# A change to a kernel

A Trainium2 kernel in Tile. Each change is traced through the code before it is run; then its result is given, and at the end why.

## The inputs

From the reference program:

~~~python
D_MODEL = 1024
BATCH = 1
SEQ = 256
DEPTH = 2
CTX_LEN = 256
GRID_W = 64
HEAD_DIM = 64
ROPE_BASE = 10000.0
Q_BLOCK = 128
EPS = 1e-6
N_MOD = 9
N_BRANCH = 4
BRANCH_W = D_MODEL // 2
A_Q_HEADS = BRANCH_W // HEAD_DIM
A_KV_HEADS = 2
A_GROUP = A_Q_HEADS // A_KV_HEADS
B_CH = BRANCH_W
CONV_W = 31
C_HEADS = BRANCH_W // (2 * HEAD_DIM)
C_V_DIM = 2 * HEAD_DIM
D_GROUPS = 4
D_GROUP_CH = BRANCH_W // D_GROUPS
D_FF = 256 * ((8 * D_MODEL // 3 + 255) // 256)
ATTN_SCALE = HEAD_DIM ** -0.5
IN_SIZES = (A_Q_HEADS * HEAD_DIM, A_KV_HEADS * HEAD_DIM, A_KV_HEADS * HEAD_DIM,
            2 * B_CH,
            C_HEADS * 2 * HEAD_DIM, C_HEADS * 2 * HEAD_DIM, C_HEADS * C_V_DIM,
            D_GROUPS * D_GROUP_CH,
            N_BRANCH * D_MODEL)
IN_COLS = sum(IN_SIZES)
kernel_name = 'hybrid_prefix_dit_block'
_drawn_inputs = setup_inputs
def setup_inputs(seed: int = 0) -> dict:
    key = jax.random.key(seed)
    ks = jax.random.split(key, 21)
    def nrm(k, shape, scale):
        return jax.random.normal(k, shape, jnp.float32) * scale
    return {
        'x': nrm(ks[0], (BATCH, SEQ, D_MODEL), 1.0),
        'c': nrm(ks[1], (BATCH, D_MODEL), 1.0),
        'ctx': nrm(ks[2], (BATCH, CTX_LEN, D_MODEL), 1.0),
        'c_ctx': nrm(ks[3], (D_MODEL,), 1.0),
        'ada_w': nrm(ks[4], (DEPTH, D_MODEL, N_MOD * D_MODEL), 0.5 * D_MODEL ** -0.5),
        'ada_b': nrm(ks[5], (DEPTH, N_MOD * D_MODEL), 0.01),
        'norm_g': 1.0 + nrm(ks[6], (DEPTH, 3, D_MODEL), 0.02),
        'ffn_w1': nrm(ks[7], (DEPTH, 2, D_MODEL, D_FF), D_MODEL ** -0.5),
        'ffn_w3': nrm(ks[8], (DEPTH, 2, D_MODEL, D_FF), D_MODEL ** -0.5),
        'ffn_w2': nrm(ks[9], (DEPTH, 2, D_FF, D_MODEL), D_FF ** -0.5),
        'w_in': nrm(ks[10], (DEPTH, D_MODEL, IN_COLS), D_MODEL ** -0.5),
        'qk_norm_a': 1.0 + nrm(ks[11], (DEPTH, 2, HEAD_DIM), 0.02),
        'conv_w': nrm(ks[12], (DEPTH, CONV_W, B_CH), CONV_W ** -0.5),
        'conv_b': nrm(ks[13], (DEPTH, B_CH), 0.01),
        'conv_ln_g': 1.0 + nrm(ks[14], (DEPTH, B_CH), 0.02),
        'conv_ln_b': nrm(ks[15], (DEPTH, B_CH), 0.01),
        'diff_lam': nrm(ks[16], (DEPTH, 4, HEAD_DIM), 0.1),
        'diff_subln_g': 1.0 + nrm(ks[17], (DEPTH, C_V_DIM), 0.02),
        'w_branch': nrm(ks[18], (DEPTH, N_BRANCH, BRANCH_W, D_MODEL), BRANCH_W ** -0.5),
        'w_out': nrm(ks[19], (DEPTH, D_MODEL, D_MODEL), D_MODEL ** -0.5),
        'final_g': 1.0 + nrm(ks[20], (D_MODEL,), 0.02),
    }
def setup_inputs(seed=0):
    import zlib
    import numpy as np
    out = dict(_drawn_inputs(seed))
    spreads = {}
    factors = {'ada_b': 3.831,
     'norm_g': 6.366,
     'qk_norm_a': 8.0,
     'conv_b': 30.493,
     'conv_ln_g': 31.728,
     'conv_ln_b': 60.013,
     'diff_lam': 3.535,
     'diff_subln_g': 27.154,
     'final_g': 8.793}
    for name, (base, spread) in spreads.items():
        noise = np.random.default_rng([zlib.crc32(name.encode()), seed]).standard_normal(out[name].shape)
        drawn = base * np.exp(spread * noise) if base else spread * noise
        out[name] = jnp.asarray(drawn.astype(out[name].dtype))
    for name, factor in factors.items():
        out[name] = (out[name] * factor).astype(out[name].dtype)
    return out
~~~

## The kernel

This version passes the check below. Parts that the changes do not touch are left out, as marked.

~~~python
import math
from contextlib import ExitStack
import numpy as np
import concourse.bacc as bacc
import concourse.bass as bass
import concourse.tile as tile
from concourse import mybir
from concourse.bass_utils import run_bass_kernel_spmd
F32 = mybir.dt.float32
F32R = mybir.dt.float32r
AF = mybir.ActivationFunctionType
ALU = mybir.AluOpType
AX = mybir.AxisListType
E = mybir.EngineType
PSUM = bass.MemoryType.PSUM
L, D, FF = 2, 1024, 2816
DB, FB = D // 128, FF // 128
T = 256
EPS = 1e-6
A_Q, A_K, A_V, B_A, B_G, C_Q, C_K, C_V, D_U, GATE = (
    0, 512, 640, 768, 1280, 1792, 2304, 2816, 3328, 3840)
TAPS = 31
PAD = 15
LAT, CTX, ALL = slice(0, T), slice(T, 2 * T), slice(0, 2 * T)
N_CHUNKS = L * ((2 * 3 * DB * FB + DB * 62 + 16 * DB + 64) // 8 + 72)
def a_cols(j):
    return np.concatenate([np.arange(64 * j, 64 * j + 64), np.arange(256 + 64 * j, 256 + 64 * j + 64)])
SMALL = {}
# ... lines 29 to 36 left out
N_SMALL = _at + 24
CONSTS = {}
# ... lines 39 to 43 left out
N_CONST = _at
EARLY = CONSTS["cos"][0]
def constants():
    out = np.zeros((128, N_CONST), np.float32)
    def put(name, a):
        o, w = CONSTS[name]
        out[:, o:o + w] = a
# ... lines 51 to 55 left out
    ang = np.tile(np.concatenate([row, row, col, col], axis=1).T, (2, 1))
# ... lines 57 to 69 left out
    return out
def spread(main, *sides):
    total, at = sum(c for c, _ in main), 0.0
    done = [0] * len(sides)
    for c, step in main:
        step()
        at += c
        for i, side in enumerate(sides):
            upto = min(len(side), int(len(side) * at / total + 1e-6))
            for f in side[done[i]:upto]:
                f()
            done[i] = upto
def stepped(steps, costs):
    return [(c, lambda: next(steps)) for c in costs]
class Chunk:
    def __init__(self, hi, lo):
        self.hi, self.lo = hi, lo
    def __getitem__(self, k):
        return self.hi[:, k], self.lo[:, k]
    def wide(self, k):
        return tuple(t[:, k:k + 4].rearrange("p a b -> p (a b)") for t in (self.hi, self.lo))
class Build:
    def __init__(self, nc, tc, es, d):
        self.nc, self.tc, self.d = nc, tc, d
        self.order = []
        self.after = self.region = None
        pool = lambda name, **kw: es.enter_context(tc.tile_pool(name=name, **kw))
        self.fix = pool("fix", bufs=1)
        self.wp = pool("wp", bufs=3)
        self.tmp = pool("tmp", bufs=2)
        self.ps = pool("ps", bufs=1, space=PSUM)
        self.dram = pool("dram", bufs=1, space=bass.MemoryType.DRAM)
        f = self.fix
        self.small = f.tile([128, N_SMALL], F32, name="small")
        self.const = f.tile([128, EARLY], F32, name="const")
        self.h = f.tile([128, DB, 2 * T], F32, name="h")
        self.nh = f.tile([128, DB, 2 * T], F32R, name="nh")
        self.nl = f.tile([128, DB, 2 * T], F32R, name="nl")
        self.st = f.tile([128, DB, 32], F32, name="st")
        self.mod = [f.tile([128, 72, 2], F32, name=f"mod{l}") for l in range(L)]
        self.eps = f.tile([128, 1], F32, name="eps")
        self.zero = f.tile([128, 1], F32, name="zero")
    def sm(self, *key):
        o, w = SMALL[key if len(key) > 1 else key[0]]
        return self.small[:, o:o + w]
    def cst(self, name):
        o, w = CONSTS[name]
        return self.const[:, o:o + w] if o < EARLY else self.late[:, o - EARLY:o - EARLY + w]
    def temp(self, name, n=512):
        return self.tmp.tile([128, n], F32, tag="t", name=name, bufs=4)
    def held(self, name, n=512):
        return self.tmp.tile([128, n], F32, tag="held", name=name, bufs=2)
    def acc(self, name):
        return self.ps.tile([128, 512], F32, tag="acc", name=name, bufs=2)
    def pair(self, name):
        return self.ps.tile([128, 512], F32, tag="pair", name=name, bufs=2)
    def aux(self, name):
        return self.ps.tile([128, 512], F32, tag="aux", name=name, bufs=4)
    def raw(self, desc, pool=None, tag="raw", bufs=3):
        i = len(self.order)
        self.order.append(desc)
        r = (pool or self.wp).tile([128, 1024], F32, tag=tag, name=f"{tag}{i}", bufs=bufs)
        with self.tc.high_priority():
            self.nc.sync.dma_start(out=r, in_=self.d["wst"][i])
        return r
    def cut(self, r, low="vector", pool=None, bufs=3):
        i = len(self.order)
        with self.tc.high_priority():
            hi, lo = ((pool or self.wp).tile([128, 8, 128], F32R, tag=n, name=f"{n}{i}", bufs=bufs) for n in ("hi", "lo"))
            hv, lv = (t.rearrange("p a b -> p (a b)") for t in (hi, lo))
            self.nc.scalar.activation(out=hv, in_=r, func=AF.Copy)
            getattr(self.nc, low).tensor_tensor(out=lv, in0=r, in1=hv.bitcast(F32), op=ALU.subtract)
        return Chunk(hi, lo)
    def chunk(self, desc):
        return self.cut(self.raw(desc))
    def columns(self, name, idx, cols):
        return [(name, idx, np.arange(128 * k, 128 * k + 128), cols) for k in range(8)]
    def column(self, name, idx, cols):
        return self.chunk(self.columns(name, idx, cols))
    def mm3(self, out, w, x, start, stop):
        mm = self.nc.tensor.matmul
        mm(out, w[0], x[0], start=start, stop=False)
        mm(out, w[0], x[1], start=False, stop=False)
        mm(out, w[1], x[0], start=False, stop=stop)
    def split(self, hi, lo, src, scale=1.0):
        nc = self.nc
        nc.scalar.activation(out=hi, in_=src, func=AF.Copy, scale=scale)
        if scale == 1.0:
            nc.vector.tensor_tensor(out=lo, in0=src, in1=hi.bitcast(F32), op=ALU.subtract)
        else:
            nc.vector.scalar_tensor_tensor(out=lo, in0=src, scalar=scale, in1=hi.bitcast(F32), op0=ALU.mult,
                                           op1=ALU.subtract)
    def n(self, k, cols):
        return self.nh[:, k, cols], self.nl[:, k, cols]
    def start(self, pool):
        nc, d = self.nc, self.d
        nc.sync.dma_start(out=self.small, in_=d["small"])
        for cols in (LAT, CTX):
            nc.sync.dma_start(out=self.h[:, :, cols], in_=d["h0"][:, :, cols])
        nc.sync.dma_start(out=self.const, in_=d["const"][:, 0:EARLY])
        raw, columns, banks = [], [], {}
        first = [(f"p{n}_{i}", f"ffn_w{n}", i) for i in (0, 1) for n in (1, 3)]
        for b in range(DB):
            i = len(self.order)
            self.order += [[("ada_w", (0,), np.arange(128 * k, 128 * k + 128),
                             np.concatenate([m * D + 128 * b + 32 * g + np.arange(32) for g in range(4) for m in (0, 1)]))
                            for k in range(4 * c, 4 * c + 4)] for c in (0, 1)]
            raw.append(pool.tile([128, DB, 256], F32, tag="adaraw", name=f"adaraw{b}", bufs=DB))
            with self.tc.high_priority():
                nc.sync.dma_start(out=raw[b].rearrange("p (c k) f -> p c (k f)", c=2),
                                  in_=d["wst"][i:i + 2].rearrange("c p f -> p c f"))
            if b < len(first):
                key, name, i = first[b]
                columns.append(self.raw(self.columns(name, (0, 0), np.arange(128 * i, 128 * i + 128))))
        nc.vector.memset(self.eps, EPS)
        nc.vector.memset(self.zero, 0.0)
        nc.vector.memset(self.st, 0.0)
        nc.scalar.activation(out=self.st[:, :, 0:2], in_=self.sm("cond").rearrange("p (k s) -> p k s", s=2),
                             func=AF.Silu)
        ssum = self.held("ssum")
        for cols in (LAT, CTX):
            q = pool.tile([128, DB, T], F32, tag="q", name=f"q{cols.start}", bufs=1)
# ... lines 192 to 195 left out
        for b in range(DB + 1):
            if b < DB:
                ps = self.aux(f"ada0{b}")
                for k in range(DB):
                    for g in range(4):
                        nc.tensor.matmul(ps[32 * g:32 * g + 32, 0:64], self.st[:, k, :],
                                         raw[b][:, k, 64 * g:64 * g + 64], start=k == 0, stop=k == DB - 1)
                if b == 0:
                    r = turn()
                    parts = [self.norm_parts(0, 0, s, r[:, c]) for s, c in enumerate((LAT, CTX))]
                t = self.temp(f"adat0{b}", 64)
                nc.vector.transpose(out=t, in_=ps[:, 0:64])
                for m in (0, 1):
                    self.modulated(0, m, t[:, 32 * m:32 * m + 2].unsqueeze(1), slice(b, b + 1))
                for part in zip(*parts):
                    for f in part:
                        f(b)
            for i in range(min(b, len(first))):
                key = first[i][0]
                if i not in banks:
                    banks[i] = (self.acc, self.pair)[i % 2](key)
                for k in range(done[i], b):
                    self.mm3(banks[i], columns[i][k], self.n(k, ALL), k == 0, k == DB - 1)
                done[i] = b
            if b < len(first):
                columns[b] = self.cut(columns[b], pool=pool, bufs=4)
        self.early = {first[i][0]: banks[i] for i in banks}
        c = pool.tile([128, 2, D], F32, tag="q", name="condrow", bufs=1)
        nc.sync.dma_start(out=c, in_=d["cond"])
        nc.scalar.activation(out=c, in_=c, func=AF.Silu)
        self.cond = self.dram.tile([128, 2, D], F32, name="cond", tag="cond", bufs=1)
        nc.sync.dma_start(out=self.cond, in_=c)
    def ada(self, l, m, pool):
        nc = self.nc
        raw, st = [], {}
        def load(k):
            raw.append(self.raw([("ada_w", (l,), np.arange(128 * k, 128 * k + 128),
                                  (m * D + 32 * g + (np.arange(DB) * 128)[:, None] + np.arange(32)[None, :]).ravel())
                                 for g in range(4)], pool, "adaraw", DB - 1))
        def step(k):
            if k == 0:
                st["ps"] = self.aux(f"ada{l}{m}")
            elif k == 1:
                load(DB - 1)
            for g in range(4):
                nc.tensor.matmul(st["ps"][32 * g:32 * g + 32, 0:256], self.st[:, k, :], raw[k][:, 256 * g:256 * g + 256],
                                 start=k == 0, stop=k == DB - 1)
            if k == DB - 1:
                t = self.temp(f"adat{l}{m}", 256)
                nc.vector.transpose(out=t, in_=st["ps"][:, 0:256])
                self.modulated(l, m, t.rearrange("p (b r) -> p b r", r=32)[:, :, 0:2])
        for k in range(DB - 1):
            load(k)
        return [lambda k=k: step(k) for k in range(DB)]
    def ada_rows(self, l, ms, pool):
        nc = self.nc
        c = pool.tile([128, 2, D], F32, name="condrow")
        nc.sync.dma_start(out=c, in_=self.cond)
        def step(m, b):
            r = self.raw([("ada_w.T", (l,), m * D + 128 * b + np.arange(128), np.arange(D))])
            products = pool.tile([128, D], F32, tag="products", name=f"products{m}{b}", bufs=1)
            for s in range(2):
                nc.vector.scalar_tensor_tensor(out=products, in0=r, scalar=1.0, in1=c[:, s], op0=ALU.mult,
                                               op1=ALU.mult, accum_out=self.mod[l][:, m * DB + b, s:s + 1])
            if b == DB - 1:
                self.modulated(l, m, self.mod[l][:, m * DB:(m + 1) * DB, :])
        return [lambda m=m, b=b: step(m, b) for m in ms for b in range(DB)]
    def modulated(self, l, m, x, blocks=slice(0, DB)):
        nc = self.nc
        n = blocks.stop - blocks.start
        v = self.mod[l][:, m * DB + blocks.start:m * DB + blocks.stop, :]
        wide = lambda a: a[:, blocks].unsqueeze(2).broadcast_to([128, n, 2])
        nc.vector.tensor_tensor(out=v, in0=x, in1=wide(self.sm("ada_b", l)[:, m * DB:(m + 1) * DB]), op=ALU.add)
        if m in (1, 4, 7):
            nc.vector.scalar_tensor_tensor(out=v, in0=v, scalar=1.0,
                                           in1=wide(self.sm("norm_g", l)[:, (m // 3) * DB:(m // 3 + 1) * DB]),
                                           op0=ALU.add, op1=ALU.mult)
        elif m in (2, 8):
            nc.vector.tensor_scalar(out=v, in0=v, scalar1=0.5, scalar2=None, op0=ALU.mult)
    def square(self, b, cols):
        nc = self.nc
        n = cols.stop - cols.start
        if b == 0:
            if cols.start == 0:
                self.ssum = self.held("ssum")
            nc.scalar.activation(out=self.ssum[:, cols], in_=self.h[:, b, cols], func=AF.Square)
            return lambda: None
        s = self.aux(f"sq{b}")
        nc.scalar.activation(out=s[:, 0:n], in_=self.h[:, b, cols], func=AF.Square)
        return lambda: nc.vector.tensor_tensor(out=self.ssum[:, cols], in0=self.ssum[:, cols], in1=s[:, 0:n], op=ALU.add)
    def rstd(self, x, n, count, name, heads=1):
# ... lines 287 to 292 left out
        r = self.tmp.tile([128, 8], F32, tag="rs", name=f"{name}_s", bufs=2)
# ... lines 294 to 296 left out
        w = self.tmp.tile([128, 512], F32, tag="rstd", name=f"{name}_w", bufs=1)
        nc.vector.tensor_copy(out=w[:, 0:n].rearrange("p (m f) -> p m f", m=m),
                              in_=r[:, 0:m].unsqueeze(2).broadcast_to([128, m, n // m]))
        def turn():
            for i in range(nt):
                nc.tensor.transpose(ps[:, 128 * i:128 * i + 128], w[:, 128 * i:128 * i + 128], self.cst("ident"))
            return ps[:, 0:n]
        return turn
    def norm_parts(self, l, which, s, r, pooled=()):
        nc = self.nc
        cols = (LAT, CTX)[s]
        md = self.mod[l]
        t = {}
        def mods(b):
            i = 3 * which * DB + b
            return md[:, i + DB, s:s + 1], md[:, i, s:s + 1]
        def start(b):
            t[b] = self.temp(f"nt{b}", T)
            scale, shift = mods(b)
            if b in pooled:
                nc.vector.tensor_tensor(out=t[b], in0=self.h[:, b, cols], in1=r, op=ALU.mult)
                nc.gpsimd.tensor_scalar(out=t[b], in0=t[b], scalar1=scale, scalar2=shift, op0=ALU.mult, op1=ALU.add)
            else:
                nc.vector.scalar_tensor_tensor(out=t[b], in0=self.h[:, b, cols], scalar=scale, in1=r, op0=ALU.mult,
                                               op1=ALU.mult)
        def high(b):
            if b in pooled:
                nc.scalar.activation(out=self.nh[:, b, cols], in_=t[b], func=AF.Copy)
            else:
                nc.scalar.activation(out=self.nh[:, b, cols], in_=t[b], func=AF.Identity, bias=mods(b)[1])
        def low(b):
            hi, lo = self.nh[:, b, cols], self.nl[:, b, cols]
            if b in pooled:
                nc.gpsimd.tensor_tensor(out=lo, in0=t[b], in1=hi.bitcast(F32), op=ALU.subtract)
            else:
                nc.vector.scalar_tensor_tensor(out=lo, in0=t[b], scalar=mods(b)[1], in1=hi.bitcast(F32), op0=ALU.add,
                                               op1=ALU.subtract)
        return start, high, low
    def norm(self, l, which, s, r):
        pooled = (3, 6)
        start, high, low = self.norm_parts(l, which, s, r, pooled)
        def step(i):
            if i - 2 in pooled:
                low(i - 2)
            if i < DB:
                start(i)
            if 0 <= i - 1 < DB:
                high(i - 1)
            if i >= 2 and i - 2 not in pooled:
                low(i - 2)
        return [lambda i=i: step(i) for i in range(DB + 2)]
    def norm_rstd(self, l, which, s):
        return self.rstd(self.ssum[:, (LAT, CTX)[s]], T, D, f"n{l}{which}{s}")
    def park(self, cols):
        self.parked = self.dram.tile([DB, 128, 512], F32, name="parked", tag="parked", bufs=1)
        for b in range(DB):
            self.nc.sync.dma_start(out=self.parked[b, :, cols], in_=self.h[:, b, cols])
    def project(self, l, m, b, block, n, x, w, h0=None, warm=False):
        p = self.acc(f"pr{l}{m}{b}")
        for k in range(n):
            self.mm3(p[:, 0:w], block(b, k), [t[:, 0:w] for t in x(k)], k == 0, k == n - 1)
            if k == n - 1:
                self.epilogue(l, m, b, p, slice(0, w), h0)()
                if warm:
                    t = self.tmp.tile([128, 1], F32, tag="warm", name="warm", bufs=1)
                    self.nc.scalar.activation(out=t, in_=self.ssum[:, 0:1], func=AF.Sqrt)
            if k % 8 == 7 or k == n - 1:
                yield
    def epilogue(self, l, m, b, p, cols, h0=None):
        h = self.h[:, b]
        for s, c in enumerate((LAT, CTX)):
            if cols.start <= c.start < cols.stop:
                self.nc.vector.scalar_tensor_tensor(out=h[:, c], in0=p[:, c], scalar=self.mod[l][:, m * DB + b, s:s + 1],
                                                    in1=(h if h0 is None else h0)[:, c], op0=ALU.mult, op1=ALU.add)
        return self.square(b, cols)
    def close(self, l, m, last, block, n, x, w, h0s, closing, fill=()):
        l2, which, first = closing
        for b in last:
            for k in range(n):
                block(b, k)
        raws = [self.raw(c) for c in first]
        self.region = self.tc.manual_schedule(engines={E.PE, E.DVE, E.Activation, E.Pool})
        self.region.__enter__()
        banks = {b: (self.acc(f"pr{l}{m}{b}"), self.pair(f"prc{l}{m}{b}")) for b in last}
        def product(s, b, k):
            c = (LAT, CTX)[s]
            self.mm3(banks[b][s][:, c], block(b, k), [t[:, c] for t in x(k)], k == 0, k == n - 1)
        for b in last:
            for k in range(n):
                product(0, b, k)
            self.epilogue(l, m, b, banks[b][0], LAT, h0s.get(b))()
        todo = [(b, k) for b in last for k in range(n)] if w > T else []
        beside = [lambda a=a: product(1, *a) for a in todo] or list(fill)
        for f in beside[:4]:
            f()
        turn = self.norm_rstd(l2, which, 0)
        for f in beside[4:8]:
            f()
        self.first = [self.cut(raws[0], "gpsimd")]
        r = turn()
        for f in beside[8:]:
            f()
        steps = self.norm(l2, which, 0, r)
        if w > T:
            adds = {}
            def end(b):
                adds[b] = self.epilogue(l, m, b, banks[b][1], CTX, h0s.get(b))
            for i, b in enumerate(last):
                at = 2 + 5 * i if len(last) > 1 else len(steps)
                steps[at:at] = [lambda b=b: end(b)]
                steps[at + 3:at + 3] = [lambda b=b: adds[b]()]
        for f in steps:
            f()
        self.first.append(self.cut(raws[1]))
        rest = lambda: self.first.append(self.cut(raws[2]))
        if w > T:
            self.after = self.context(l2, which, rest)
        else:
            rest()
    def context(self, l, which, rest):
        turn = []
        def norm():
            for f in self.norm(l, which, 1, turn[0]()):
                f()
        return [lambda: (turn.append(self.norm_rstd(l, which, 1)), rest()), norm]
    def halves(self, banks, widths):
        for part in (LAT, CTX):
            for i, (p, n) in enumerate(zip(banks, widths)):
                for k in range(DB):
                    if n >= part.stop:
                        self.mm3(p[:, part], self.first[i][k], self.n(k, part), k == 0, k == DB - 1)
                    if part is LAT and (i, k) in ((0, 7), (1, 2)) and self.after:
                        self.after.pop(0)()
        self.region.__exit__(None, None, None)
    def ffn_first(self, l, j):
        return [self.columns(n, (l, j), np.arange(128 * i, 128 * i + 128))
                for n, i in (("ffn_w1", 0), ("ffn_w3", 0), ("ffn_w1", 1))]
    def ffn(self, l, j, streams, rounds, closing):
        nc = self.nc
        w = T * len(streams)
        cols = slice(0, w)
        with self.tc.tile_pool(name=f"ffn{l}{j}", bufs=1) as pool:
            gh = pool.tile([128, FB, w], F32R, name="gh")
            gl = pool.tile([128, FB, w], F32R, name="gl")
            early = self.early
            if not early:
                early = {n: p(n) for n, p in (("p1_0", self.acc), ("p3_0", self.pair), ("p1_1", self.acc))}
                self.halves(early.values(), (w, w, w))
            self.early = None
            todo = [(m, k) for m in range(DB) for k in range(FB)]
            chunks = {}
            def column(name, i, key, bank):
                if key in early:
                    return early[key]
                wk = self.column(name, (l, j), np.arange(128 * i, 128 * i + 128))
                p = bank(key)
                for k in range(DB):
                    self.mm3(p[:, cols], wk[k], self.n(k, cols), k == 0, k == DB - 1)
                return p
            def up(i):
                p1 = column("ffn_w1", i, f"p1_{i}", self.acc)
                yield
                p3 = column("ffn_w3", i, f"p3_{i}", self.pair)
                s = self.temp(f"s{i}")
                nc.scalar.activation(out=s[:, cols], in_=p1[:, cols], func=AF.Silu)
                nc.vector.tensor_tensor(out=s[:, cols], in0=s[:, cols], in1=p3[:, cols], op=ALU.mult)
                self.split(gh[:, i, cols], gl[:, i, cols], s[:, cols])
                yield
            def block(m, k):
                c, r = divmod(m * FB + k, 8)
                if c not in chunks:
                    chunks[c] = self.chunk([("ffn_w2", (l, j), np.arange(128 * k, 128 * k + 128),
                                             np.arange(128 * b, 128 * b + 128)) for b, k in todo[8 * c:8 * c + 8]])
                return chunks[c][r]
            m = 2 if j == 0 else 8
            last = DB - 1 if closing else DB
            down = lambda b: self.project(l, m, b, block, FB, lambda k: (gh[:, k], gl[:, k]), w, warm=b == DB - 2)
            main = [s for i in range(FB) for s in stepped(up(i), (8, 8))]
            main += [s for b in range(last) for s in stepped(down(b), (8, 8, 6))]
            spread(main[:8])
            spread(main[8:], self.ada_rows(*rounds, pool) if rounds else ())
            if closing:
                self.close(l, m, (last,), block, FB, lambda k: (gh[:, k], gl[:, k]), w, {}, closing)
    def mixing_first(self, l):
        return [self.columns("w_in", (l,), np.arange(c, c + 128)) for c in (A_K, A_V, B_G)]
    def mixing(self, l, closing):
        nc = self.nc
        S = 2 if l == 0 else 1
        streams = (0, 1)[:S]
        w = T * S
        cols = slice(0, w)
        lam_init = 0.8 - 0.6 * math.exp(-0.3 * l)
        with self.tc.tile_pool(name=f"mix{l}", bufs=2) as mp:
            tl = lambda tag, name, bufs, shape=(128, 512), dt=F32: mp.tile(list(shape), dt, tag=tag, name=name,
                                                                            bufs=bufs)
            early = {"ak": self.pair("ak"), "av": self.pair("av"), "bg0": self.acc("bg0")}
            self.late = mp.tile([128, N_CONST - EARLY], F32, name="late", bufs=1)
            self.halves(early.values(), (512, 512, w))
            nc.sync.dma_start(out=self.late, in_=self.d["const"][:, EARLY:])
            z = [self.h[:, m, cols] for m in range(DB)]
            self.park(cols)
            y = {}
            def y_tiles(br, i):
                if (br, i) not in y:
                    y[br, i] = (tl("yh", f"yh{br}{i}", 8, (128, w), F32R), tl("yl", f"yl{br}{i}", 8, (128, w), F32R))
                return y[br, i]
            def win(base, n, name, columns=None):
                if name in early:
                    return early[name]
                wk = self.column("w_in", (l,), np.arange(base, base + 128) if columns is None else columns)
                p = self.acc(name)
                for k in range(DB):
                    self.mm3(p[:, 0:n], wk[k], self.n(k, slice(0, n)), k == 0, k == DB - 1)
                return p
            cw = tl("cw", "cw", 1, (128, 4, TAPS))
            nc.vector.tensor_scalar(out=cw, in0=self.sm("conv_w", l).rearrange("p (i k) -> p i k", k=TAPS),
                                    scalar1=0.5, scalar2=None, op0=ALU.mult)
            conv_out = [tl(f"cv{i}", f"cv{i}", 1, (128, S, T)) for i in range(4)]
            pads, half = {}, {}
            def b_gate(i):
                p = win(B_G + 128 * i, w, f"bg{i}")
                half[i] = self.temp(f"bth{i}")
                nc.scalar.activation(out=half[i][:, 0:w], in_=p[:, 0:w], func=AF.Tanh, scale=0.5)
            def b_value(i):
                p = win(B_A + 128 * i, w, f"ba{i}")
                yp = tl("yp", f"yp{i}", 2, (128, S, T + 2 * PAD))
                nc.gpsimd.memset(yp[:, :, 0:PAD], 0.0)
                nc.gpsimd.memset(yp[:, :, PAD + T:], 0.0)
                nc.vector.scalar_tensor_tensor(out=yp[:, :, PAD:PAD + T],
                                               in0=half[i][:, 0:w].rearrange("p (s t) -> p s t", t=T), scalar=1.0,
                                               in1=p[:, 0:w].rearrange("p (s t) -> p s t", t=T),
                                               op0=ALU.add, op1=ALU.mult)
                pads[i] = yp
# ... lines 530 to 563 left out
            def conv_rstd():
                cn["r"] = self.rstd(cn["s2"][:, 0:w], w, 512, f"cln{l}")
            def conv_turn():
                cn["r"] = cn["r"]()
            def conv_norm(i):
                o = conv_out[i].rearrange("p s t -> p (s t)")
                nc.vector.tensor_tensor(out=o, in0=o, in1=cn["r"], op=ALU.mult)
                nc.gpsimd.tensor_scalar(out=o, in0=o, scalar1=self.sm("ln_g", l)[:, i:i + 1],
                                        scalar2=self.sm("ln_b", l)[:, i:i + 1], op0=ALU.mult, op1=ALU.add)
                t = self.temp(f"cth{i}")
                nc.scalar.activation(out=t[:, 0:w], in_=o, func=AF.Tanh, scale=0.5)
                nc.vector.scalar_tensor_tensor(out=o, in0=t[:, 0:w], scalar=1.0, in1=o, op0=ALU.add, op1=ALU.mult)
                yh, yl = y_tiles(1, i)
                self.split(yh, yl, o, 0.5)
            fsd, fab = {}, {}
            def f_columns(g):
                p = win(D_U + 128 * g, w, f"du{g}")
                u = self.temp(f"u{g}")
                nc.scalar.activation(out=u[:, 0:w], in_=p[:, 0:w], func=AF.Copy)
                uv = u[:, 0:w].rearrange("p (s e t) -> p s e t", e=2, t=128)
                sd = tl("e", f"sd{g}", 4, (128, S, 2, 128))
                nc.vector.tensor_tensor(out=sd[:, :, 0], in0=uv[:, :, 0], in1=uv[:, :, 1], op=ALU.add)
                nc.vector.tensor_tensor(out=sd[:, :, 1], in0=uv[:, :, 0], in1=uv[:, :, 1], op=ALU.subtract)
                fsd[g] = sd
            def f_channels(g):
                for s in range(S):
                    q = self.aux(f"fa{g}{s}")
                    for e in range(2):
                        nc.tensor.matmul(q[:, 256 * e:256 * e + 256], fsd[g][:, s, e], self.cst("chan"), start=True,
                                         stop=True)
                    a = tl("pt", f"ab{g}{s}", 4, (128, 2, 2, 128))
                    nc.scalar.activation(out=a.rearrange("p e c f -> p (e c f)"), in_=q, func=AF.Copy)
                    fab[g, s] = a
            def f_tokens(g):
                o = self.aux(f"fo{g}")
                for s in range(S):
                    for e, (cn_, sn_) in enumerate((("ce", "se"), ("co", "so"))):
                        v = o[:, 256 * s + 128 * e:256 * s + 128 * e + 128]
                        nc.tensor.matmul(v, fab[g, s][:, e, 0], self.cst(cn_), start=True, stop=False)
                        nc.tensor.matmul(v, fab[g, s][:, e, 1], self.cst(sn_), start=False, stop=True)
                yh, yl = y_tiles(3, g)
                src = o[:, 0:w].rearrange("p (s e r) -> p s r e", s=S, e=2)
                form = lambda a: a.rearrange("p (s r e) -> p s r e", s=S, e=2)
                self.split(form(yh), form(yl), src)
            def rope(t):
                rot = self.temp("rot", T)
                nc.vector.stream_shuffle(out=rot, in_=t[:, LAT], mask=[(i + 16) % 32 for i in range(32)])
                nc.vector.tensor_tensor(out=t[:, LAT], in0=t[:, LAT], in1=self.cst("cos"), op=ALU.mult)
                nc.vector.tensor_tensor(out=rot, in0=rot, in1=self.cst("sin"), op=ALU.mult)
                nc.vector.tensor_tensor(out=t[:, LAT], in0=t[:, LAT], in1=rot, op=ALU.add)
            HALF = ((slice(0, 64), slice(64, 128)), (slice(64, 128), slice(0, 64)))
            def stack_q(t, n, name):
                out = []
                for a, (own, other) in enumerate(HALF):
                    sq = tl("sq", f"{name}{a}", 4, (128, w), F32R)
                    nc.scalar.activation(out=sq[own, 0:n], in_=t[own, 0:n], func=AF.Copy)
                    nc.vector.tensor_tensor(out=sq[other, 0:n], in0=t[own, 0:n], in1=sq[own, 0:n].bitcast(F32),
                                            op=ALU.subtract)
                    out.append(sq)
                return out
            def stack_k(t, name):
                out = []
                for a, (own, other) in enumerate(HALF):
                    kh = tl("kk", f"{name}h{a}", 6, (128, 512), F32R)
                    kl = tl("kk", f"{name}l{a}", 6, (128, 512), F32R)
                    for dst in (own, other):
                        nc.scalar.activation(out=kh[dst], in_=t[own], func=AF.Copy)
                    nc.vector.tensor_tensor(out=kl[own], in0=t[own], in1=kh[own].bitcast(F32), op=ALU.subtract)
                    nc.vector.tensor_copy(out=kl[other], in_=kl[own].bitcast(F32))
                    out.append((kh, kl))
                return out
            def qk_normed(p, n, g, name):
                t, s = self.held(f"{name}t"), self.temp(f"{name}s")
                nc.scalar.activation(out=t[:, 0:n], in_=p[:, 0:n], func=AF.Copy)
                nc.scalar.activation(out=s[:, 0:n], in_=p[:, 0:n], func=AF.Square)
                turn = self.rstd(s[:, 0:n], n, 64, name, 2)
                def finish():
                    nc.vector.scalar_tensor_tensor(out=t[:, 0:n], in0=t[:, 0:n], scalar=g, in1=turn(), op0=ALU.mult,
                                                   op1=ALU.mult)
                    rope(t)
                    return t
                return finish
# ... lines 646 to 659 left out
            def scaled(e, nk, by):
                nc.vector.tensor_scalar(out=e[:, 0:nk], in0=e[:, 0:nk], scalar1=by, scalar2=None, op0=ALU.mult)
            def turned(e, nk, name):
                p = self.aux(f"tp{name}")
                for k in range(nk // 128):
                    nc.tensor.transpose(p[:, 128 * k:128 * k + 128], e[:, 128 * k:128 * k + 128], self.cst("ident"))
                t = tl("pt", f"pt{name}", 4)
                nc.scalar.activation(out=t[:, 0:nk], in_=p[:, 0:nk], func=AF.Copy)
                return t
# ... lines 669 to 672 left out
            def a_k():
                turn = qk_normed(win(A_K, 512, "ak"), 512, self.sm("qk_g", l)[:, 1:2], f"ak{l}")
                return lambda: ak.extend(stack_k(turn(), "ak"))
            def a_v():
                p = win(A_V, 512, "av")
                t = self.temp("avt")
                nc.scalar.activation(out=t, in_=p, func=AF.Copy)
                tp = self.aux("avp")
                for k in range(4):
                    nc.tensor.transpose(tp[:, 128 * k:128 * k + 128], t[:, 128 * k:128 * k + 128], self.cst("ident"))
                nc.scalar.activation(out=va.rearrange("p a b -> p (a b)"), in_=tp, func=AF.Copy)
            def a_q(j):
                aq[j] = qk_normed(win(None, w, f"aq{j}", a_cols(j)), w, qg, f"aq{l}{j}")
            def a_q_turn(j):
                aq[j] = stack_q(aq[j](), w, f"aq{j}")
            def a_scores(j, qt):
                for a in range(2):
                    e, st, nk = scores(aq[j][a], ak[a], qt, f"a{j}{qt}{a}")
                    scaled(e, nk, st[:, 1:2])
                    ae[j, qt, a] = e, nk
            def a_turn(j, qt):
                at[j, qt] = [turned(*ae[j, qt, a], f"a{j}{qt}{a}") for a in range(2)]
            def a_values(j, qt):
                yh, yl = y_tiles(0, j)
                o = self.aux(f"ao{j}{qt}")
                n, k0 = (4, 0) if qt < 2 else (2, 2)
                for k in range(n):
                    for a in range(2):
                        nc.tensor.matmul(o[64 * a:64 * a + 64, 0:128], va[:, k0 + k, 64 * a:64 * a + 64],
                                         at[j, qt][a][:, 128 * k:128 * k + 128], start=k == 0, stop=k == n - 1)
                qs = slice(128 * qt, 128 * qt + 128)
                self.split(yh[:, qs], yl[:, qs], o[:, 0:128])
# ... lines 705 to 732 left out
            def c_q(h):
                p = win(C_Q + 128 * h, w, f"cq{h}")
                t = self.held(f"cqt{h}")
                nc.scalar.activation(out=t[:, 0:w], in_=p[:, 0:w], func=AF.Copy, scale=0.125)
                rope(t)
                cq[h] = stack_q(t, w, f"cq{h}")
            def c_k(h):
                p = win(C_K + 128 * h, 512, f"ck{h}")
                t = self.held(f"ckt{h}")
                nc.scalar.activation(out=t, in_=p, func=AF.Copy)
                rope(t)
                ck[h] = stack_k(t, f"ck{h}")
            def c_scores(h, qt):
                e0, s0, nk = scores(cq[h][0], ck[h][0], qt, f"c{h}{qt}0")
                e1, s1, nk = scores(cq[h][1], ck[h][1], qt, f"c{h}{qt}1")
                nc.vector.tensor_tensor(out=s1[:, 1:2], in0=s1[:, 1:2], in1=lam[:, 2:3], op=ALU.mult)
                scaled(e1, nk, s1[:, 1:2])
                nc.vector.scalar_tensor_tensor(out=e0[:, 0:nk], in0=e0[:, 0:nk], scalar=s0[:, 1:2], in1=e1[:, 0:nk],
                                               op0=ALU.mult, op1=ALU.add)
                ce[h, qt] = e0, nk
            def c_turn(h, qt):
                ct[h, qt] = turned(*ce[h, qt], f"c{h}{qt}")
            def c_values(h, qt):
                s = qt // 2
                if qt == 0:
                    co[h] = self.held(f"oc{h}")
                oc = co[h]
                n, k0 = (4, 0) if s == 0 else (2, 2)
                o = self.aux(f"co{h}{qt}")
                for k in range(n):
                    nc.tensor.matmul(o[:, 0:128], vc[:, k0 + k, 128 * h:128 * h + 128],
                                     ct[h, qt][:, 128 * k:128 * k + 128], start=k == 0, stop=k == n - 1)
                nc.scalar.activation(out=oc[:, 128 * qt:128 * qt + 128], in_=o[:, 0:128], func=AF.Copy)
            def c_norm(h, qt):
                if qt == 2 * S - 1:
                    oc, q = co[h], self.temp(f"oq{h}")
                    nc.scalar.activation(out=q[:, 0:w], in_=oc[:, 0:w], func=AF.Square)
                    cr[h] = self.rstd(q[:, 0:w], w, 128, f"cs{l}{h}")
            def c_out(h, qt):
                if qt == 2 * S - 1:
                    oc = co[h][:, 0:w]
                    nc.vector.scalar_tensor_tensor(out=oc, in0=oc, scalar=lam[:, 3:4], in1=cr[h](), op0=ALU.mult,
                                                   op1=ALU.mult)
                    self.split(*y_tiles(2, h), oc)
            gates = {}
            def gate(br, m):
                p = win(GATE + br * D + 128 * m, w, f"g{br}{m}")
                gates[br, m] = tl("gate", f"gt{br}{m}", 3, (128, w))
                nc.scalar.activation(out=gates[br, m], in_=p[:, 0:w], func=AF.Tanh, scale=0.5)
            def branch(br, m2, first):
                rows = (lambda k: a_cols(k)) if br == 0 else (lambda k: np.arange(128 * k, 128 * k + 128))
                ch = self.chunk([("w_branch", (l, br), rows(k), np.arange(128 * m, 128 * m + 128))
                                 for m in (m2, m2 + 1) for k in range(4)])
                for m in (m2, m2 + 1):
# ... lines 787 to 792 left out
                    if not first:
                        nc.gpsimd.tensor_tensor(out=z[m], in0=t, in1=z[m], op=ALU.add)
            def finish(ms):
                for m in ms:
                    self.split(self.nh[:, m, cols], self.nl[:, m, cols], z[m], 0.5)
            def merge(br, first=False, last=False):
                out = [(8, lambda m=m: gate(br, m)) for m in range(3)]
                for m2 in range(0, DB, 2):
                    out.append((8, lambda m2=m2: branch(br, m2, first)))
                    out += [(8, lambda m=m: gate(br, m)) for m in (m2 + 3, m2 + 4) if m < DB]
                    if last and m2 >= 4:
                        out.append((0, lambda m2=m2: finish(range(6) if m2 == 4 else (m2, m2 + 1))))
                return out
            h0, columns = {}, {}
            def block(b, k):
                if b not in columns:
                    columns[b] = self.column("w_out", (l,), np.arange(128 * b, 128 * b + 128))
                return columns[b][k]
            def fetch(b):
                h0[b] = tl("pt", f"h0{b}", 4)
                nc.sync.dma_start(out=h0[b][:, cols], in_=self.parked[b, :, cols])
            mixed = lambda k: (self.nh[:, k], self.nl[:, k])
            def out_proj(b):
                fetch(b)
                next(self.project(l, 5, b, block, DB, mixed, w, h0[b], b == DB - 3))
            pairs = [(j, qt) for j in range(4) for qt in range(2 * S)]
            n = len(pairs)
            def lagged(stages, extra):
                side = []
                lag = max(d for d, _ in stages)
                for i in range(n + lag):
                    side += extra.get(i, [])
                    for d, f in stages:
                        if 0 <= i - d < n:
                            side.append(lambda f=f, a=pairs[i - d]: f(*a))
                return side
# ... lines 829 to 847 left out
            def four(g):
                return [(8, lambda: f_columns(g)), (8, lambda: f_columns(g + 1)), (8 * S, lambda: f_channels(g)),
                        (4 * S, lambda: f_tokens(g)), (8 * S, lambda: f_channels(g + 1)),
                        (4 * S, lambda: f_tokens(g + 1))]
# ... lines 852 to 861 left out
    def run(self):
        nc = self.nc
        self.region = self.tc.manual_schedule(engines={E.PE, E.DVE, E.Activation, E.Pool, E.SP})
        self.region.__enter__()
        with self.tc.tile_pool(name="first", bufs=1) as pool:
# ... lines 867 to 882 left out
    def put(key, v):
        o, w = SMALL[key]
        out[:, o:o + w] = v
# ... lines 886 to 898 left out
def kernel(**inputs):
# ... lines 900 to 909 left out
    d = {n: nc.dram_tensor(n, v.shape, F32, kind="ExternalInput").ap() for n, v in arrays.items()}
    d["wst"] = nc.dram_tensor("wst", (N_CHUNKS, 128, 1024), F32, kind="ExternalInput").ap()
    d["out"] = nc.dram_tensor("out", (128, 8, T), F32, kind="ExternalOutput").ap()
# ... lines 913 to 918 left out
        at = 0
# ... lines 920 to 932 left out
~~~

## The check

Each version is built for the chip and then run in the instruction-level simulator with its race detector on. The run must end, and the outputs must be finite and agree with the reference within bounds. A version can fail by a data race, a semaphore race, a deadlock, NaN or inf, wrong values, a read of memory that it has not written, or a refusal by the build. The simulator fills memory that was never written with NaN and refuses most reads of bytes that still belong to an earlier tile. Tile gives a tile its slot at its first write; tiles of one tag take their slots in the order in which the code first writes them, while other ready work may be reordered; a deadlock over slots is found when the kernel is built.

## Change 1, to the kernel above

~~~diff
--- before.py
+++ after.py
@@ -132,10 +132,13 @@
         with self.tc.high_priority():
             self.nc.sync.dma_start(out=r, in_=self.d["wst"][i])
         return r
-    def cut(self, r, low="vector", pool=None, bufs=3):
+    def cut(self, r, low="vector", pool=None, bufs=3, into=None):
         i = len(self.order)
         with self.tc.high_priority():
-            hi, lo = ((pool or self.wp).tile([128, 8, 128], F32R, tag=n, name=f"{n}{i}", bufs=bufs) for n in ("hi", "lo"))
+            if into is None:
+                hi, lo = ((pool or self.wp).tile([128, 8, 128], F32R, tag=n, name=f"{n}{i}", bufs=bufs) for n in ("hi", "lo"))
+            else:
+                hi, lo = (into[:, c].rearrange("p (a b) -> p a b", a=8) for c in (0, 1))
             hv, lv = (t.rearrange("p a b -> p (a b)") for t in (hi, lo))
             self.nc.scalar.activation(out=hv, in_=r, func=AF.Copy)
             getattr(self.nc, low).tensor_tensor(out=lv, in0=r, in1=hv.bitcast(F32), op=ALU.subtract)
@@ -247,15 +250,13 @@
         for k in range(DB - 1):
             load(k)
         return [lambda k=k: step(k) for k in range(DB)]
-    def ada_rows(self, l, ms, pool):
+    def ada_rows(self, l, ms, cond, products):
         nc = self.nc
-        c = pool.tile([128, 2, D], F32, name="condrow")
-        nc.sync.dma_start(out=c, in_=self.cond)
+        nc.sync.dma_start(out=cond, in_=self.cond)
         def step(m, b):
             r = self.raw([("ada_w.T", (l,), m * D + 128 * b + np.arange(128), np.arange(D))])
-            products = pool.tile([128, D], F32, tag="products", name=f"products{m}{b}", bufs=1)
             for s in range(2):
-                nc.vector.scalar_tensor_tensor(out=products, in0=r, scalar=1.0, in1=c[:, s], op0=ALU.mult,
+                nc.vector.scalar_tensor_tensor(out=products[:, s], in0=r, scalar=1.0, in1=cond[:, s], op0=ALU.mult,
                                                op1=ALU.mult, accum_out=self.mod[l][:, m * DB + b, s:s + 1])
             if b == DB - 1:
                 self.modulated(l, m, self.mod[l][:, m * DB:(m + 1) * DB, :])
@@ -369,30 +370,34 @@
                 self.nc.vector.scalar_tensor_tensor(out=h[:, c], in0=p[:, c], scalar=self.mod[l][:, m * DB + b, s:s + 1],
                                                     in1=(h if h0 is None else h0)[:, c], op0=ALU.mult, op1=ALU.add)
         return self.square(b, cols)
-    def close(self, l, m, last, block, n, x, w, h0s, closing, fill=()):
+    def close(self, l, m, last, block, n, x, w, h0s, closing, fill=(), early=0):
         l2, which, first = closing
-        for b in last:
-            for k in range(n):
-                block(b, k)
-        raws = [self.raw(c) for c in first]
-        self.region = self.tc.manual_schedule(engines={E.PE, E.DVE, E.Activation, E.Pool})
-        self.region.__enter__()
         banks = {b: (self.acc(f"pr{l}{m}{b}"), self.pair(f"prc{l}{m}{b}")) for b in last}
         def product(s, b, k):
             c = (LAT, CTX)[s]
             self.mm3(banks[b][s][:, c], block(b, k), [t[:, c] for t in x(k)], k == 0, k == n - 1)
-        for b in last:
-            for k in range(n):
-                product(0, b, k)
-            self.epilogue(l, m, b, banks[b][0], LAT, h0s.get(b))()
-        todo = [(b, k) for b in last for k in range(n)] if w > T else []
+        todo = [(b, k) for b in last for k in range(n)]
+        for b, k in todo[:early]:
+            product(0, b, k)
+            product(1, b, k)
+        todo = todo[early:]
+        for b, k in todo:
+            block(b, k)
+        raws = [self.raw(c) for c in first]
+        self.region = self.tc.manual_schedule(engines={E.PE, E.DVE, E.Activation, E.Pool})
+        self.region.__enter__()
+        for b, k in todo:
+            product(0, b, k)
+            if k == n - 1:
+                self.epilogue(l, m, b, banks[b][0], LAT, h0s.get(b))()
+        todo = todo if w > T else []
         beside = [lambda a=a: product(1, *a) for a in todo] or list(fill)
         for f in beside[:4]:
             f()
         turn = self.norm_rstd(l2, which, 0)
         for f in beside[4:8]:
             f()
-        self.first = [self.cut(raws[0], "gpsimd")]
+        self.first = [] if early else [self.cut(raws[0], "gpsimd")]
         r = turn()
         for f in beside[8:]:
             f()
@@ -401,13 +406,16 @@
             adds = {}
             def end(b):
                 adds[b] = self.epilogue(l, m, b, banks[b][1], CTX, h0s.get(b))
+            if early:
+                steps += [lambda i=i: self.first.append(self.cut(raws[i])) for i in (0, 1)]
             for i, b in enumerate(last):
-                at = 2 + 5 * i if len(last) > 1 else len(steps)
+                at = max(5 * ((i + 1) * n - early) - 24, 0) // 8
                 steps[at:at] = [lambda b=b: end(b)]
                 steps[at + 3:at + 3] = [lambda b=b: adds[b]()]
         for f in steps:
             f()
-        self.first.append(self.cut(raws[1]))
+        if len(self.first) == 1:
+            self.first.append(self.cut(raws[1]))
         rest = lambda: self.first.append(self.cut(raws[2]))
         if w > T:
             self.after = self.context(l2, which, rest)
@@ -438,6 +446,7 @@
         with self.tc.tile_pool(name=f"ffn{l}{j}", bufs=1) as pool:
             gh = pool.tile([128, FB, w], F32R, name="gh")
             gl = pool.tile([128, FB, w], F32R, name="gl")
+            spare = lambda i, name, dt: pool.tile([128, 2, D], dt, tag=f"spare{i}", name=name, bufs=1)
             early = self.early
             if not early:
                 early = {n: p(n) for n, p in (("p1_0", self.acc), ("p3_0", self.pair), ("p1_1", self.acc))}
@@ -465,18 +474,21 @@
             def block(m, k):
                 c, r = divmod(m * FB + k, 8)
                 if c not in chunks:
-                    chunks[c] = self.chunk([("ffn_w2", (l, j), np.arange(128 * k, 128 * k + 128),
-                                             np.arange(128 * b, 128 * b + 128)) for b, k in todo[8 * c:8 * c + 8]])
+                    raw = self.raw([("ffn_w2", (l, j), np.arange(128 * k, 128 * k + 128),
+                                     np.arange(128 * b, 128 * b + 128)) for b, k in todo[8 * c:8 * c + 8]])
+                    at = c - (DB * FB // 8 - 5) if closing else -1
+                    chunks[c] = self.cut(raw, into=spare(at, f"w2_{c}", F32R) if at in (0, 1) else None)
                 return chunks[c][r]
             m = 2 if j == 0 else 8
-            last = DB - 1 if closing else DB
-            down = lambda b: self.project(l, m, b, block, FB, lambda k: (gh[:, k], gl[:, k]), w, warm=b == DB - 2)
+            last = DB - 2 if closing else DB
+            down = lambda b: self.project(l, m, b, block, FB, lambda k: (gh[:, k], gl[:, k]), w, warm=b == DB - 3)
             main = [s for i in range(FB) for s in stepped(up(i), (8, 8))]
             main += [s for b in range(last) for s in stepped(down(b), (8, 8, 6))]
             spread(main[:8])
-            spread(main[8:], self.ada_rows(*rounds, pool) if rounds else ())
+            spread(main[8:-3], self.ada_rows(*rounds, spare(0, "cond", F32), spare(1, "prods", F32)) if rounds else ())
+            spread(main[-3:])
             if closing:
-                self.close(l, m, (last,), block, FB, lambda k: (gh[:, k], gl[:, k]), w, {}, closing)
+                self.close(l, m, (DB - 2, DB - 1), block, FB, lambda k: (gh[:, k], gl[:, k]), w, {}, closing, (), 4)
     def mixing_first(self, l):
         return [self.columns("w_in", (l,), np.arange(c, c + 128)) for c in (A_K, A_V, B_G)]
     def mixing(self, l, closing):
~~~

### Trace

1. Hunks in order.
   - `cut` gains `into`: hi and lo become the two 1024-column halves of a given tile instead of `hi`/`lo` slots of `wp`.
   - `ada_rows` takes `cond` and `products` tiles, and `products[:, s]` is now per stream.
   - `close` gains `early`. Banks are named before the blocks load, the first `early` blocks are multiplied for both streams before the region, and the cuts of `raws[0]`/`raws[1]` move for that caller.
   - The position formula `at` changes.
   - `ffn` gains `spare` tiles (`spare0`, `spare1`, bufs=1). Two w2 chunks go there, `last` becomes `DB - 2`, `warm` moves to b=5, and `spread` is divided in three.

2. Chunk arithmetic. Blocks are numbered `m * FB + k`, 8*22 = 176 of them, so chunks are 0..21. Projection b=5 ends at index 131, which is chunk 16, r=3. Closing starts at index 132, chunk 16, r=4. `early=4` uses 132..135, the rest of chunk 16. The 40 left are 136..175, chunks 17..21. `DB * FB // 8 - 5` is 17, so chunks 17 and 18 get `at` 0 and 1, and 19, 20, 21 use `wp`. No chunk straddles the early cut.

3. Do the `wp` slots deadlock? The order of first writes in tag `hi` is 14, 15, 16, 19, 20, 21 with three slots. Chunk 21 takes the slot of 16, whose last readers are the early products, written before `for b, k in todo: block(b, k)`. Chunks 19 and 20 replace 14 and 15, used up within b=5. Raw slots turn over through the cuts of 17..21, and each of the three `raws` follows one of those cuts. Nothing waits for later code.

4. Can chunk 17 land on `cond` while it is still read? Both use tag `spare0` with one slot. `cond` is written first, by `nc.sync.dma_start(out=cond, in_=self.cond)`. All row steps are emitted in `spread(main[8:-3], ...)`: at its end `at == total`, so `upto` equals the side's length. Chunk 17 is first requested in `close`, after `main[-3:]`, so `cond` has its last reader earlier in code and Tile makes the new first write wait for its release. The same holds for `prods` and chunk 18. Without `rounds` only the w2 tiles use these tags.

5. Shapes of the new operands. `into[:, c]` is [128, 1024], rearranged to [128, 8, 128], and `hv` flattens it back. `Chunk.__getitem__` slices [128, 128], as before. ScalarE writes hi in F32R, and VectorE subtracts with `hv.bitcast(F32)`. Both halves are written before a product reads them. `cond` is [128, 2, 1024], like `self.cond`, and `products[:, s]` is [128, 1024] against `r`. These are SBUF operands on all 128 partitions, starting in quadrant 0.

6. Space in `ffn`, w=512, bytes per partition.
   - `gh`+`gl`: 90112. `h`, `nh`, `nl`: 49152. `st`: 1024. `mod`: 1152. `eps`, `zero` padded: 64.
   - `wp`: 36864. `tmp`: 8192 + 4096 + 64 + 2048 + 32 = 14432.
   - Subtotal 192800; spares 16384 make 209184.
   - The Trainium skill's SBUF page gives about 208 KiB usable, leaving about 3,600 bytes, or about 900 floats, for `small` and the early constants.
   - The visible uses of `small` are ada_b 144, norm_g 48, conv_w 248, the trailing 24 and a few narrow vectors, roughly 500. The early constants hold the 128-column identity plus entries not shown.
   
   The tables are left out, so the total cannot be closed exactly; what is visible fits with a few hundred floats over.

7. Can `product(1, ...)` leave `gh` when w is 256? The early loop has no `w > T` guard, and `CTX` is 256:512. The printed mixing code has `S = 1` for l=1, while its `halves` takes widths `(512, 512, w)`, so the ffn before it must normalise both streams. The only ffn after the l=1 mixing is the last one. `run` is partly left out, but a closing ffn at w=256 has no later norm to serve. Mixing calls with `early` 0 on the printed default, where the loop is empty.

8. PSUM groups. For b=6, LAT goes to an `acc` tile and CTX to a `pair` tile, each in its own bank. `start` is only at k=0 and `stop` at k=21. Early products cover k=0..3 and the region covers k=4..21, so each group starts once and is complete. The PSUM page warns that one `first_mm` clears the bits of a whole bank; no other group is open in either bank. b=7 takes the second `acc` and `pair` slots after projection b=5's epilogue frees its bank. First-write order acc6, pair6, acc7, pair7 matches the code.

9. LAT epilogues: `if k == n - 1` fires after index 153 for b=6 and 175 for b=7, before `norm_rstd(l2, which, 0)`. Blocks 0..5 have already squared both streams through `project`, so `ssum` LAT has all eight terms.

10. CTX epilogues. For ffn, `at` is (5*18-24)//8 = 8 and (5*40-24)//8 = 22. `steps` holds 10 norm steps and 2 cuts. After the insertions the order is norm 0..7, end 6, norm 8, norm 9, add 6, cut 0, cut 1, end 7, add 7. Slice insertion past the end appends, so 22 and 25 stay in order. Both additions precede `self.context`, whose `norm_rstd` reads `ssum` CTX. For mixing with n=8 and two last blocks, `at` is 16//8 = 2 and 56//8 = 7, equal to the old `2 + 5 * i`.

11. Slots inside the manual region. Cut 0 takes chunk 19's slot and cut 1 chunk 20's. All 40 CTX products are issued by `beside[8:]` before `steps` run, so ScalarE's wait is met by PE work earlier in PE order. PE's next need is `halves`, after end 6 and end 7 free the pair banks. `turn()` needs only LAT statistics. No cycle is seen. `self.first` then holds cuts 0 and 1; `len(self.first) == 1` is false, and `rest` adds cut 2 at `(0, 7)`, before `i = 2` reads it.

12. Row modulations. Dividing `spread` emits the side steps earlier than before relative to `main`, so gates cannot arrive later than their readers. `warm` at b=5 reads `ssum[:, 0:1]`, written since b=0, into a scratch tile with no reader.

13. `ada_rows` changed signature, and its printed caller matches it. Lines 829–847, 852–861 and parts of `run` are left out and cannot be inspected for another call.

14. Weighing. The riskiest new access is the write of w2 chunk 17 over `cond`. It is closed by `spread(main[8:-3], ...)` emitting every reader first and by the tag `spare0` with `bufs=1`. The remaining doubt is space, with about 3.6 KB left for two small tables. The forecast is that this version will pass.

Verdict before the run: it passes the check (chance of passing: 82 in 100).

### Result

The version passed the check.

## Why change 1 passed

A near version deadlocked:

~~~text
DeadlockException: Deadlock detected!
Tile hi136_2826 (needed by I-2828, InstActivation from kernel.py::140) is waiting for a slot of tag 'hi' of pool 'wp' (bufs=3); all of that tag's slots are held by hi132_2782, hi134_2814, hi135_2820.
Tile raw138_2842 (needed by I-2843, InstDMACopy from kernel.py::133) is waiting for a slot of tag 'raw' of pool 'wp' (bufs=3); all of that tag's slots are held by raw135_2824, raw136_2830, raw137_2836.
If the tiles on a line above must be live at the same time, raise bufs= for their tag or give some of them another tag.
  line 913, in kernel: with tile.TileContext(nc) as tc, ExitStack() as es:
~~~

From that version to this one (the hunks that bear on the fault; 2 others are left out):

~~~diff
--- before.py
+++ after.py
@@ -133,8 +133,11 @@
             self.nc.sync.dma_start(out=r, in_=self.d["wst"][i])
         return r
-    def cut(self, r, low="vector", pool=None, bufs=3):
+    def cut(self, r, low="vector", pool=None, bufs=3, into=None):
         i = len(self.order)
         with self.tc.high_priority():
-            hi, lo = ((pool or self.wp).tile([128, 8, 128], F32R, tag=n, name=f"{n}{i}", bufs=bufs) for n in ("hi", "lo"))
+            if into is None:
+                hi, lo = ((pool or self.wp).tile([128, 8, 128], F32R, tag=n, name=f"{n}{i}", bufs=bufs) for n in ("hi", "lo"))
+            else:
+                hi, lo = (into[:, c].rearrange("p (a b) -> p a b", a=8) for c in (0, 1))
             hv, lv = (t.rearrange("p a b -> p (a b)") for t in (hi, lo))
             self.nc.scalar.activation(out=hv, in_=r, func=AF.Copy)
@@ -248,13 +251,11 @@
             load(k)
         return [lambda k=k: step(k) for k in range(DB)]
-    def ada_rows(self, l, ms, pool):
+    def ada_rows(self, l, ms, cond, products):
         nc = self.nc
-        c = pool.tile([128, 2, D], F32, name="condrow")
-        nc.sync.dma_start(out=c, in_=self.cond)
+        nc.sync.dma_start(out=cond, in_=self.cond)
         def step(m, b):
             r = self.raw([("ada_w.T", (l,), m * D + 128 * b + np.arange(128), np.arange(D))])
-            products = pool.tile([128, D], F32, tag="products", name=f"products{m}{b}", bufs=1)
             for s in range(2):
-                nc.vector.scalar_tensor_tensor(out=products, in0=r, scalar=1.0, in1=c[:, s], op0=ALU.mult,
+                nc.vector.scalar_tensor_tensor(out=products[:, s], in0=r, scalar=1.0, in1=cond[:, s], op0=ALU.mult,
                                                op1=ALU.mult, accum_out=self.mod[l][:, m * DB + b, s:s + 1])
             if b == DB - 1:
@@ -370,21 +371,25 @@
                                                     in1=(h if h0 is None else h0)[:, c], op0=ALU.mult, op1=ALU.add)
         return self.square(b, cols)
-    def close(self, l, m, last, block, n, x, w, h0s, closing, fill=()):
+    def close(self, l, m, last, block, n, x, w, h0s, closing, fill=(), early=0):
         l2, which, first = closing
-        for b in last:
-            for k in range(n):
-                block(b, k)
-        raws = [self.raw(c) for c in first]
-        self.region = self.tc.manual_schedule(engines={E.PE, E.DVE, E.Activation, E.Pool})
-        self.region.__enter__()
         banks = {b: (self.acc(f"pr{l}{m}{b}"), self.pair(f"prc{l}{m}{b}")) for b in last}
         def product(s, b, k):
             c = (LAT, CTX)[s]
             self.mm3(banks[b][s][:, c], block(b, k), [t[:, c] for t in x(k)], k == 0, k == n - 1)
-        for b in last:
-            for k in range(n):
-                product(0, b, k)
-            self.epilogue(l, m, b, banks[b][0], LAT, h0s.get(b))()
-        todo = [(b, k) for b in last for k in range(n)] if w > T else []
+        todo = [(b, k) for b in last for k in range(n)]
+        for b, k in todo[:early]:
+            product(0, b, k)
+            product(1, b, k)
+        todo = todo[early:]
+        for b, k in todo:
+            block(b, k)
+        raws = [self.raw(c) for c in first]
+        self.region = self.tc.manual_schedule(engines={E.PE, E.DVE, E.Activation, E.Pool})
+        self.region.__enter__()
+        for b, k in todo:
+            product(0, b, k)
+            if k == n - 1:
+                self.epilogue(l, m, b, banks[b][0], LAT, h0s.get(b))()
+        todo = todo if w > T else []
         beside = [lambda a=a: product(1, *a) for a in todo] or list(fill)
         for f in beside[:4]:
@@ -439,4 +447,5 @@
             gh = pool.tile([128, FB, w], F32R, name="gh")
             gl = pool.tile([128, FB, w], F32R, name="gl")
+            spare = lambda i, name, dt: pool.tile([128, 2, D], dt, tag=f"spare{i}", name=name, bufs=1)
             early = self.early
             if not early:
@@ -466,6 +475,8 @@
                 c, r = divmod(m * FB + k, 8)
                 if c not in chunks:
-                    chunks[c] = self.chunk([("ffn_w2", (l, j), np.arange(128 * k, 128 * k + 128),
-                                             np.arange(128 * b, 128 * b + 128)) for b, k in todo[8 * c:8 * c + 8]])
+                    raw = self.raw([("ffn_w2", (l, j), np.arange(128 * k, 128 * k + 128),
+                                     np.arange(128 * b, 128 * b + 128)) for b, k in todo[8 * c:8 * c + 8]])
+                    at = c - (DB * FB // 8 - 5) if closing else -1
+                    chunks[c] = self.cut(raw, into=spare(at, f"w2_{c}", F32R) if at in (0, 1) else None)
                 return chunks[c][r]
             m = 2 if j == 0 else 8
@@ -475,7 +486,8 @@
             main += [s for b in range(last) for s in stepped(down(b), (8, 8, 6))]
             spread(main[:8])
-            spread(main[8:], self.ada_rows(*rounds, pool) if rounds else ())
+            spread(main[8:-3], self.ada_rows(*rounds, spare(0, "cond", F32), spare(1, "prods", F32)) if rounds else ())
+            spread(main[-3:])
             if closing:
-                self.close(l, m, (DB - 2, DB - 1), block, FB, lambda k: (gh[:, k], gl[:, k]), w, {}, closing)
+                self.close(l, m, (DB - 2, DB - 1), block, FB, lambda k: (gh[:, k], gl[:, k]), w, {}, closing, (), 4)
     def mixing_first(self, l):
         return [self.columns("w_in", (l,), np.arange(c, c + 128)) for c in (A_K, A_V, B_G)]
~~~

The weak place is weight storage at the closing. Tag `hi` has three slots. Blocks 132 to 175 lie in chunks 16 to 21, and every block is loaded before the region's products are written.

The near version ran `block(b, k)` over all 44 blocks first. Chunks 16, 17 and 18 then held all three slots and chunk 19 could not be cut. The message fits: `hi136_2826` waits while `hi132_2782`, `hi134_2814` and `hi135_2820` hold the tag. `raw138_2842` waits behind `raw135_2824`, `raw136_2830` and `raw137_2836`. These are likely chunk 19's cut and the first of `raws`. The readers that would free a slot come later, inside the `manual_schedule` region that keeps PE in code order: chunk 16's CTX products stand behind all the LAT products, and those include the ones that need chunk 19.

Two edits break this. `for b, k in todo[:early]` multiplies the last four blocks of chunk 16 for both streams before the loads, so its slot returns. `into=spare(at, f"w2_{c}", F32R) if at in (0, 1) else None` puts chunks 17 and 18 outside `wp`. Only 19, 20 and 21 remain for three slots, and their cuts free the raw slots for `raws`. The spares are safe because `spread(main[8:-3], ...)` emits every use of `cond` and `products` before chunk 17 is written. The deciding rule, that a tile waits for a slot of its tag, comes from the message.

On a chip. No chip run of this version is shown, and a pass in the simulator leaves that open.

The trace in hindsight. The forecast was right, and step 3 decided it: `hi` takes 14, 15, 16, 19, 20, 21 over three slots, where the near version needed a fourth slot for 19 while 16, 17 and 18 held all three. Step 4 closes reuse of the spares. Recounted: chunk 16 ends at 135, 40 blocks remain, insertion places are 8 and 22, and space comes to 209184 with about 3,600 bytes left for `small` and the early constants. Step 14 ranked `cond` reuse above the slot count, though both were closed. Step 6's remainder rested on left-out table sizes; the pass settles that the build found room. Steps 7, 10 and 13 leaned on unseen calls (in `run`, and mixing's `close` with two last blocks); the pass shows no failure there.

To carry over. When loads are hoisted ahead of the products that read them, count the distinct chunks live at that point, including one partly used by the previous block, against the tag's `bufs`, and then count the raw tiles queued behind them.
